# A change to a kernel

A Trainium2 kernel in raw Bass. Each change is traced through the code before it is run; then its result is given, and at the end why.

## The inputs

From the reference program:

~~~python
D_MODEL = 1024
BATCH = 1
SEQ = 512
DEPTH = 1
CONV_WIDTH = 512
CONV_KERNEL = 31
N_HEADS = 8
QK_NOPE_DIM = 64
QK_ROPE_DIM = 32
V_HEAD_DIM = 64
Q_LORA_RANK = 384
KV_LORA_RANK = 256
ROPE_THETA = 10000.0
Q_BLOCK = 128
QK_HEAD_DIM = QK_NOPE_DIM + QK_ROPE_DIM
MLA_WIDTH = N_HEADS * V_HEAD_DIM
D_FF = 2816
FFN_KERNEL = 3
N_BRANCHES = 2
NORM_EPS = 1e-6
IN_SPLITS = (2 * CONV_WIDTH, Q_LORA_RANK, KV_LORA_RANK, QK_ROPE_DIM, N_BRANCHES * D_MODEL)
D_IN = 2 * CONV_WIDTH + Q_LORA_RANK + KV_LORA_RANK + QK_ROPE_DIM + N_BRANCHES * D_MODEL
ATT_HEADS = 8
ATT_HEAD_DIM = 128
KV_LATENT = 256
IDX_HEADS = 8
IDX_DIM = 64
TOPK_MAX = 256
ATT_SCALE = ATT_HEAD_DIM ** -0.5
INDEX_SCALE = (IDX_HEADS ** -0.5) * (IDX_DIM ** -0.5)
DN_HEADS = 8
DN_DK = 128
DN_DV = 128
CONV_WIDTH_2 = 4
CHUNK = 64
N_GROUPS = 4
EXPERTS_PER_GROUP = 8
N_EXPERTS = N_GROUPS * EXPERTS_PER_GROUP
EXPERT_TOPK = 2
EXPERT_FF = 512
MOE_BLOCK = 128
LN_EPS = 1e-5
RMS_EPS = 1e-6
N_IN = sum(COL_SIZES)
def setup_inputs(seed=0):
    out = dict(first_inputs(seed))
    for name, value in second_inputs(seed + 1).items():
        if name != "x":
            out[name + "_2"] = value
    return out
def setup_inputs(seed=0):
    import zlib
    import numpy as np
    out = dict(_drawn_inputs(seed))
    spreads = {}
    factors = {'norm1_g': 4.662,
     'conv_dw_b': 3.056,
     'conv_ln_g': 4.217,
     'conv_ln_b': 4.872,
     'b_conv_out': 3.364,
     'q_norm_g': 8.0,
     'kv_norm_g': 8.0,
     'norm2_g': 3.224,
     'ffn_dw_b': 3.06,
     'b_ada_2': 3.941,
     'kv_norm_g_2': 8.0,
     'dn_norm_g_2': 26.552}
    for name, (base, spread) in spreads.items():
        noise = np.random.default_rng([zlib.crc32(name.encode()), seed]).standard_normal(out[name].shape)
        drawn = base * np.exp(spread * noise) if base else spread * noise
        out[name] = jnp.asarray(drawn.astype(out[name].dtype))
    for name, factor in factors.items():
        out[name] = (out[name] * factor).astype(out[name].dtype)
    return out
~~~

## The kernel

This version passes the check below. Parts that the changes do not touch are left out, as marked.

~~~python
from contextlib import ExitStack
import numpy as np
import concourse.bass as bass
from concourse import mybir
ACT = mybir.ActivationFunctionType
ALU = mybir.AluOpType
AX = mybir.AxisListType
F32 = mybir.dt.float32
I32 = mybir.dt.int32
BF16 = mybir.dt.bfloat16
U32 = mybir.dt.uint32
P = 128
S = 512
# ... lines 14 to 37 left out
class Plan:
# ... lines 39 to 70 left out
    def pair(self, first, second, blocks, between=lambda: None):
# ... lines 72 to 75 left out
        for j, (name, i, engine) in enumerate((first, second)):
            self.pair_of[name, i] = len(self.pair_at)
            self.job(name, i, engine, shared=(at, CHUNK), bank=bank + j)
            if j == 0:
                between()
# ... lines 81 to 212 left out
def experts_array(inputs):
    gate, up = inputs["w_gate_2"][0], inputs["w_up_2"][0]
    half = EF // 2
    both = np.concatenate([gate[:, :, :half], up[:, :, :half], gate[:, :, half:], up[:, :, half:]], axis=2)
# ... lines 217 to 227 left out
def down_array(inputs):
# ... lines 229 to 231 left out
    for g, (half, tile) in {A11: (0, 0), A12: (1, 0), A21: (0, 1), A22: (1, 1)}.items():
        out[:, g] = w[half, :, :, :, tile].transpose(2, 1, 0, 3)
# ... lines 234 to 274 left out
class Core:
    def __init__(self, nc, ctx, plan, args):
# ... lines 277 to 285 left out
        self.arena = self.sb("arena", [P, ARENA])
# ... lines 287 to 290 left out
        rows = nc.dram_tensor("expert_rows", [NB * SLOTS, D], F32, kind="Internal").ap()
# ... lines 292 to 300 left out
    def sem(self, name):
        if name not in self.sems:
            self.sems[name] = self.ctx.enter_context(self.nc.semaphore(name))
        return self.sems[name]
# ... lines 305 to 324 left out
    def put_away(self, name, i):
        who, value = self.plan.emptied[name, i]
        return self.sem("emptied_" + who), value
    def landed(self, at):
# ... lines 329 to 466 left out
def weight_sums(c, v, n):
# ... lines 468 to 470 left out
    v.wait_ge(*c.landed(at))
# ... lines 472 to 502 left out
def pair_opens(c, pe, h, fresh):
# ... lines 504 to 506 left out
    if fresh:
        half = c.ones[:, :].bitcast(BF16)
        pe.matmul(c.bank(*h.second), half[:, 0:P], half.unsqueeze(1).to_broadcast([P, 2, 2 * P]), start=True, stop=True)
    pe.wait_ge(*c.landed(h.at))
# ... lines 511 to 556 left out
def first_pe(c, pe):
# ... lines 558 to 566 left out
    def gemm(name, i, rhs, tiles, ready=None, since=0):
# ... lines 568 to 570 left out
        for k in range(tiles):
            if k == 0 or (at + k) % CHUNK == 0:
                pe.wait_ge(*c.landed(at + k))
# ... lines 574 to 607 left out
    for t in range(TT):
        pe.wait_ge(*c.bank_free("v", t))
        bank = c.bank("v", t)
        pe.wait_ge(*c.landed(c.plan.first["v", t]))
# ... lines 612 to 684 left out
def first_act(c, a):
# ... lines 686 to 693 left out
    used = [0]
    def squares(source, tiles, before=lambda k: None, tables=False):
        for k in range(tiles):
# ... lines 697 to 699 left out
            if k >= 4:
                used[0] += 1
                a.wait_ge(c.sem("squares_used"), used[0])
            a.activation(sq[:, k % 4, :], source(k), ACT.Square).then_inc(c.sem("squares"), 1)
        used[0] += tiles - 1 - max(tiles - 4, 0)
# ... lines 705 to 707 left out
        a.activation(rstd if out is None else out, bank, ACT.Sqrt, bias=eps, scale=1.0 / width) \
# ... lines 709 to 729 left out
    used[0] += 2
# ... lines 731 to 739 left out
    used[0] += 1
# ... lines 741 to 845 left out
def first_dve(c, v):
# ... lines 847 to 872 left out
    for part in (6.28125, 0.0019340515136718750, 1.2556138e-6):
        v.scalar_tensor_tensor(ang, turns, -part, ang, ALU.mult, ALU.add)
# ... lines 875 to 995 left out
    for t in range(DT):
# ... lines 997 to 1004 left out
        last = k == 3
        left, right = mg[:, t, 0:HALF_S], mg[:, t, HALF_S:S]
        if t < 4:
            m = v.tensor_tensor(t1[:, k, :], right, left, ALU.subtract)
            if last:
                m.then_inc(c.sem("moving_sums"), 1)
        else:
            m = v.tensor_tensor(t3[:, k, :], right, mg[:, k, HALF_S:S], ALU.subtract)
            if last:
                m.then_inc(c.sem("moving_sums"), 1)
            m = v.tensor_tensor(t2[:, k, :], right, t1[:, k, :], ALU.subtract)
            if last:
# ... lines 1017 to 1019 left out
            if last:
# ... lines 1021 to 1143 left out
NE, NG, EG, EF = 32, 4, 8, 512
# ... lines 1145 to 1163 left out
BLK = 32
# ... lines 1165 to 1185 left out
def plan_second(p):
# ... lines 1187 to 1292 left out
    p.job("rank", 0, "dve", bank=RANK_BANK)
# ... lines 1294 to 1322 left out
def sums(c, pe, name, tiles, source, counted, squares, used=True):
# ... lines 1324 to 1330 left out
def second_pe(c, pe):
# ... lines 1332 to 1339 left out
    def gemm(name, i, rhs, tiles, ready=None):
# ... lines 1341 to 1343 left out
        for k in range(tiles):
            if k == 0 or (at + k) % CHUNK == 0:
                pe.wait_ge(*c.landed(at + k))
# ... lines 1347 to 1363 left out
    for t in range(TT):
        pe.wait_ge(*c.bank_free("sm", t))
        bank = c.bank("sm", t)
        pe.wait_ge(*c.landed(c.plan.first["sm", t]))
# ... lines 1368 to 1388 left out
    for i in range(2 * TT):
# ... lines 1390 to 1392 left out
        pe.wait_ge(*c.landed(c.plan.first["vh", i]))
# ... lines 1394 to 1557 left out
    def out_gemm(i):
# ... lines 1559 to 1561 left out
        for k in range(DT):
            if DT * k % CHUNK == 0:
                pe.wait_ge(*c.landed(at + DT * k))
# ... lines 1565 to 1576 left out
    def router(t):
        pe.wait_ge(*c.bank_free("rt", t))
        bank, turned = c.bank("rt", t), h3_turned(c, t)
        pe.wait_ge(c.sem("route_weights"), 16)
        for k in range(DT):
            if k % 4 == 0:
                pe.wait_ge(*c.put_away("ht", 2 * t + k // 4))
            m = pe.matmul(bank[:, 0:36], turned[:, k, :], c.route_w[:, k, :], start=k == 0, stop=k == DT - 1)
# ... lines 1585 to 1597 left out
    pe.wait_ge(*c.bank_free("rank", 0))
    ranks = c.bank("rank", 0)[:, 0:160].rearrange("p (t e) -> p t e", e=NE)
# ... lines 1600 to 1607 left out
def second_act(c, a):
# ... lines 1609 to 1615 left out
    sem = c.sem
# ... lines 1617 to 1699 left out
    def compact(b):
# ... lines 1701 to 1703 left out
        for r in range(0, P, BLK):
            last = a.activation(out[r:r + BLK, 4 * b:4 * b + 4, :], m[r:r + BLK, :, r:r + BLK], ACT.Copy)
        last.then_inc(sem("compacted"), 1)
    def expand(b):
# ... lines 1708 to 1710 left out
        for at, of in ((Y0_, YC_), (X0_, XC_)):
            out = c.view(at + 512 * (b % 2), 4, P)
            blocks = c.view(of, BLK, 32).rearrange("p s h -> p h s")
            for r in range(0, P, BLK):
                last = a.activation(out[r:r + BLK, :, r:r + BLK], blocks[r:r + BLK, 4 * b:4 * b + 4, :], ACT.Copy)
        last.then_inc(sem("expanded"), 1)
    a.wait_ge(*c.put_away("o2", n - 1))
    for i, t in enumerate(DC_ORDER):
# ... lines 1719 to 1721 left out
        if i == 8:
            for half in range(2):
                a.wait_ge(c.sem(f"x_spilled{half}"), 32)
# ... lines 1725 to 1828 left out
def second_dve(c, v):
# ... lines 1830 to 1834 left out
    sm, sem = c.small, c.sem
# ... lines 1836 to 1923 left out
    cum, last = sm[:, CUM_S:CUM_S + 32], sm[:, LAST_S:LAST_S + 32]
# ... lines 1925 to 1934 left out
    def part(rows, b):
# ... lines 1936 to 1954 left out
    def query_products(b):
# ... lines 1956 to 1961 left out
        v.tensor_tensor(part(q, b), part(q, b), decay_view(c, b).rearrange("p (j q) -> p j q", j=4), ALU.mult) \
# ... lines 1963 to 1985 left out
    for i, t in enumerate(DC_ORDER):
# ... lines 1987 to 2000 left out
        if i == 4:
            v.wait_ge(*c.put_away("G", 0))
            v.tensor_tensor(sm[:, ET_S:ET_S + 32], last, cum, ALU.subtract).then_inc(sem("powers"), 1)
# ... lines 2004 to 2031 left out
    def merge_32(pair):
# ... lines 2033 to 2036 left out
        for b in pair:
            v.wait_ge(*c.finished("vt", b))
            bank = c.bank("vt", b)
            v.tensor_tensor(part(v_, b), wide(bank), per_head(BV_S, b), ALU.mult).then_inc(c.emptied("dve", "vt", b), 1)
# ... lines 2041 to 2053 left out
    for t in range(TT):
        pair, ahead = (2 * t, 2 * t + 1), (2 * t + 2, 2 * t + 3)
        v.drain()
        for b in pair if t else ():
            v.wait_ge(*c.finished("kS", b))
            bank = c.bank("kS", b)
            for j in range(4):
                rows = part(v_, b)[:, j, :]
# ... lines 2062 to 2067 left out
        for b in pair if t + 1 < TT else ():
            v.wait_ge(*c.finished("kt", b))
            bank = c.bank("kt", b)
            v.tensor_tensor(part(k_, b), wide(bank), per_head(ET_S, b), ALU.mult).then_inc(c.emptied("dve", "kt", b), 1)
# ... lines 2072 to 2148 left out
    for t in range(TT):
        mean, rstd = sm[:, MV_S + 2 * t:MV_S + 2 * t + 1], sm[:, RSTD_S + t:RSTD_S + t + 1]
        for f in range(2):
            part = slice(512 * f, 512 * f + 512)
            v.wait_ge(*c.finished("wo2", 2 * t + f))
            bank = c.bank("wo2", 2 * t + f)
            v.tensor_tensor(htok[:, t, part], bank, gate1[:, part], ALU.mult).then_inc(c.emptied("dve", "wo2", 2 * t + f), 1)
            v.drain()
            v.tensor_tensor(z[:, t, part], z[:, t, part], htok[:, t, part], ALU.add)
            v.drain()
            v.bn_stats(stats[:, t, f, :], z[:, t, part])
# ... lines 2160 to 2162 left out
        for f in range(2):
            part = slice(512 * f, 512 * f + 512)
            v.scalar_tensor_tensor(htok[:, t, part], z[:, t, part], mean, gs[:, part], ALU.subtract, ALU.mult)
# ... lines 2166 to 2168 left out
        for f in range(2):
            part = slice(512 * f, 512 * f + 512)
            v.scalar_tensor_tensor(htok[:, t, part], htok[:, t, part], rstd, bs[:, part], ALU.mult, ALU.add) \
# ... lines 2172 to 2182 left out
def second_pool(c, g):
# ... lines 2184 to 2204 left out
    for half in range(2):
        g.wait_ge(c.sem(f"x_spilled{half}"), 32)
# ... lines 2207 to 2256 left out
    for side in range(2):
# ... lines 2258 to 2318 left out
LASTG_S = 264
# ... lines 2320 to 2322 left out
def route_dve(c, v):
# ... lines 2324 to 2371 left out
    v.wait_ge(*c.finished("rank", 0))
    bank = c.bank("rank", 0)
    rank, total = bank[:, 0:TT * NE].rearrange("p (t e) -> p t e", t=TT), bank[:, TT * NE:TT * NE + NE]
    here = c.small[:, HERE_S:HERE_S + TT * NE].rearrange("p (t e) -> p t e", t=TT)
    v.scalar_tensor_tensor(here, T(RT_SEL, TT, NE), APART, rank, ALU.mult, ALU.add)
# ... lines 2377 to 2387 left out
    v.scalar_tensor_tensor(pos, rank, float(SLOTS), nb.unsqueeze(1).to_broadcast([P, TT, NE]), ALU.is_ge, ALU.mult)
    v.drain()
    v.tensor_tensor(pos, pos, rank, ALU.add).then_inc(c.emptied("dve", "rank", 0), 1)
# ... lines 2391 to 2404 left out
    gates = c.small[:, GATE_S:GATE_S + 8].rearrange("p (k t) -> p k t", k=2)
    zg, den = T(RT_S + 16, TT), T(RT_S + 20, TT)
    red(zg, T(RT_EXP, TT, NG), ALU.add)
    v.tensor_scalar(den, ex[:, 16:20], 1.0, None, ALU.add)
    v.drain()
    tt(den, den, zg, ALU.mult)
    v.reciprocal(gates[:, 0, :], den)
    v.drain()
    tt(gates[:, 1, :], gates[:, 0, :], ex[:, 16:20], ALU.mult)
    last = c.small[:, LASTG_S:LASTG_S + TT * LAST].rearrange("p (t e) -> p t e", t=TT)
    for k, at in enumerate((RT_OH1, RT_OH2)):
        tt(T(RT_X + 64 * k, TT, LAST), T(at, TT, NE)[:, :, NE - LAST:],
           gates[:, k, :].unsqueeze(2).to_broadcast([P, TT, LAST]), ALU.mult)
    tt(last, T(RT_X, TT, LAST), T(RT_X + 64, TT, LAST), ALU.add)
    be = T(RT_BE, OVER + 1)
    x = r[0:1, RT_X:RT_X + OVER * NE].rearrange("p (a b) -> p a b", a=OVER)
    tt(x, end[0:1].unsqueeze(1).to_broadcast([1, OVER, NE]),
       T(RT_BLK, OVER)[0:1].unsqueeze(2).to_broadcast([1, OVER, NE]), ALU.is_le)
    red(be[0:1, 0:OVER], x, ALU.add)
    v.tensor_scalar(be[0:1, 0:OVER], be[0:1, 0:OVER], float(NE - 1), None, ALU.min)
    v.tensor_copy(be[0:1, OVER:OVER + 1], end[0:1, NE - 1:NE])
    v.drain()
    v.tensor_copy(c.small[0:1, BLK_S:BLK_S + OVER + 1].bitcast(I32), be[0:1]).then_inc(c.sem("blocks"), 1)
    residual(c, v, TT - 1)
def pair_slots(c, p):
    here = c.small[:, HERE_S:HERE_S + TT * NE].rearrange("p (t e) -> p t e", t=TT)[:, :, 2 * p:2 * p + 2]
    slot = c.small[:, SLOT_S:SLOT_S + SLOTS].unsqueeze(1).unsqueeze(1)
    return (c.view(XS_, TT, 2, SLOTS), slot.to_broadcast([P, TT, 2, SLOTS]),
            here.unsqueeze(3).to_broadcast([P, TT, 2, SLOTS]))
def slots_of_pair(c, v, p):
    if p:
        v.wait_ge(c.sem("gathered"), 2 * p)
    v.tensor_tensor(*pair_slots(c, p), ALU.is_equal).then_inc(c.sem("slots"), 1)
def route_counts(c, g):
    r = c.route
    g.iota(r[:, RT_DESC:RT_DESC + 8], pattern=[[-1, 8]], base=8, channel_multiplier=0, allow_small_or_imprecise_dtypes=True)
    g.iota(r[:, RT_THR:RT_THR + 7], pattern=[[SLOTS, 7]], base=SLOTS, channel_multiplier=0,
           allow_small_or_imprecise_dtypes=True)
    g.iota(r[:, RT_HOME:RT_HOME + NE], pattern=[[SLOTS, NE]], base=0, channel_multiplier=0,
           allow_small_or_imprecise_dtypes=True)
    g.iota(r[:, RT_AWAY:RT_AWAY + NE], pattern=[[-SLOTS, NE]], base=SLOTS * (NE - 1), channel_multiplier=0,
           allow_small_or_imprecise_dtypes=True)
    g.iota(c.small[:, SLOT_S:SLOT_S + SLOTS], pattern=[[1, SLOTS]], base=int(APART), channel_multiplier=0,
           allow_small_or_imprecise_dtypes=True)
    g.memset(r[:, RT_SEL + 128:RT_SEL + 160], 0.0)
    g.iota(r[:, RT_BLK:RT_BLK + OVER], pattern=[[1, OVER]], base=0, channel_multiplier=0,
           allow_small_or_imprecise_dtypes=True)
    g.drain()
    g.memset(c.cons[:, 3:4], 0.0).then_inc(c.sem("counts"), 1)
def route_pool(c, g):
    g.wait_ge(c.sem("destinations"), 1)
    g.wait_ge(c.sem("zeroed"), 32)
    htok = c.view(HTOK_, TT, D)
    for k in range(2):
        for t in range(TT):
            i = FAR_S + 4 * k + t
            g.indirect_dma_start(
                out=c.xs_rows, out_offset=bass.IndirectOffsetOnAxis(ap=c.small[:, i:i + 1].bitcast(U32), axis=0),
                in_=htok[:, t, :], in_offset=None, bounds_check=NB * SLOTS - 1, oob_is_err=False) \
                .then_inc(c.sem("scattered"), 16)
HALF = EF // 2
XS_ = QE_
XST_ = XS_ + 512
HB_ = XST_ + 4 * 512
assert HB_ + 2 * HALF <= MSK_ + 8 * P
SG_ = RT_
HT_ = SG_ + 2 * HALF
YO_ = HT_ + 2 * HALF
GR_ = YO_ + 3 * 512
MID = NE // 2
LAST = 2
GT_, GSEL_ = Q_ + 2 * D, Q_ + 3 * D
OVER_TURNED, OVER_HIDDEN, OVER_OUT = 2, 1, MID % 3
TOGETHER = 4
GU_BANK, Y_BANK, T_BANK, H_BANK = 0, 2, 4, 6
RANK_BANK = H_BANK
assert GR_ + 512 <= ARENA
def expert_place(c, n, part):
    i = 3 * (n % 3) + part
    if i < 4:
# ... lines 2485 to 2491 stand in the diff
        if turned:
            pe.wait_ge(*turned(part))
        pe.wait_ge(*landed(part))
        for k in range(4):
            d = 4 * part + k
            row = xsT[:, d % 4, d // 4 * SLOTS:(d // 4 + 1) * SLOTS]
            for side in range(2):
# ... lines 2499 to 2504 stand in the diff
    w = expert_place(c, n, 2).rearrange("p (f h n) -> p f h n", f=4, h=2)
    for f in range(4):
        row = hT[:, f % 2, f // 2 * SLOTS:(f // 2 + 1) * SLOTS]
        for side in range(2):
            m = pe.matmul(out[side * SLOTS:(side + 1) * SLOTS], row, w[:, f, side, :], start=f == 0, stop=f == 3)
    m.then_inc(last, 1)
def expert_turn(c, pe, source, bank, n, last):
    for k in range(n):
        m = pe.transpose(c.ps[:, bank, k * P:(k + 1) * P], source[:, k * P:(k + 1) * P], c.ident[:, :])
    m.then_inc(last, 1)
def over_rows(c):
    return c.view(XS_, 512)
def turned_view(c, b):
    return c.view(XST_ + b * 512, 4, P)
def hidden_view(c, b):
    return c.view(HB_ + b * HALF, HALF)
def hidden_turned_view(c, b):
    return c.view(HT_ + b * HALF, 2, P)
def over_count(c, engine):
    engine.wait_ge(c.sem("blocks"), 1)
    return engine.value_load(c.small[0:1, BLK_S + OVER:BLK_S + OVER + 1].bitcast(I32), min_val=0, max_val=OVER)
def over_blocks(engine, used, body):
    with engine.Fori(0, OVER // TOGETHER) as i:
        with engine.If(i * TOGETHER < used):
            for j in range(TOGETHER):
                body(i * TOGETHER + j)
def slot_rows(blocks, n):
    return blocks[n].rearrange("s (h n) -> h s n", h=2)
def load_expert(c, sp, n, part):
    sp.dma_start(expert_place(c, n, part), c.args["experts"][n, part]).then_inc(c.sem(f"expert{part}_{n % 3}"), 16)
def first_experts(c, sp):
    sp.wait_ge(*c.finished("P1", 2 * TT - 1))
    load_expert(c, sp, 1, 1)
def experts_sp(c, sp):
    def load(n, part):
        load_expert(c, sp, n, part)
    sp.wait_ge(*c.finished("ba", DT - 1))
    load(2, 0)
    sp.wait_ge(*c.finished("bd", DT - 1))
    load(0, 0)
    load(0, 1)
    sp.wait_ge(*c.put_away("bd", DT - 1))
    load(1, 2)
    sp.wait_ge(*c.finished("wo2", 2 * TT - 1))
    load(0, 2)
    load(1, 0)
    load(2, 1)
    sp.wait_ge(*c.finished("rt", TT - 1))
    sp.wait_ge(c.sem("residual"), TT)
    load(2, 2)
    def body(i):
        e = sp.value_load(c.small[0:1, bass.ds(i + BLK_S, 1)].bitcast(I32), min_val=0, max_val=NE - 1)
        sp.wait_ge(c.sem("over_free"), i + 1)
        sp.wait_ge(c.sem("down_done"), MID)
        sp.wait_ge(c.sem("gathered"), MID + 2)
        sp.wait_ge(c.sem("slots"), MID // 2 + 2)
        sp.wait_ge(c.sem("scattered"), 16 * 2 * TT)
        for part in range(3):
            sp.dma_start(expert_place(c, MID - 1, part),
                         c.args["experts"][bass.ds(e, 1), part].rearrange("a p n -> (a p) n")) \
                .then_inc(c.sem("over_weights"), 16)
        for side in range(2):
            sp.dma_start(over_rows(c)[side * SLOTS:(side + 1) * SLOTS],
                         c.xs_blocks[bass.ds(i + NE, 1)].rearrange("a s (h n) -> h (a s) n", h=2)[side]) \
                .then_inc(c.sem("over_weights"), 16)
    for n in range(3, NE):
        if n == MID + 2:
            over_blocks(sp, over_count(c, sp), body)
            sp.wait_ge(c.sem("over_done"), 1)
        sp.wait_ge(c.sem("half_done"), n - 2)
        load(n, 0)
        sp.wait_ge(c.sem("gate_up_done"), n - 2)
        load(n, 1)
        sp.wait_ge(c.sem("down_done"), n - 2)
        load(n, 2)
def experts_pe(c, pe):
    def gather(p, side):
        slots, htok = c.view(XS_, TT, P), c.view(HTOK_, TT, D)
        pe.wait_ge(c.sem("slots"), p + 1)
        if p:
            pe.wait_ge(c.sem("rows_copied"), 4 * (p - 1) + 2 * side + 2)
        for k in range(4):
            d = 4 * side + k
            for t in range(TT):
                m = pe.matmul(c.ps[:, T_BANK + side, k * P:(k + 1) * P], htok[:, t, d * P:(d + 1) * P], slots[:, t, :],
                              start=t == 0, stop=t == TT - 1)
        m.then_inc(c.sem("gathered"), 1)
    def turn_last():
        pe.wait_ge(c.sem("slots"), NE // 2 + LAST)
        for e in range(LAST):
            slots = c.view(GSEL_ + 512 * e, TT, P)
            for t in range(TT):
                m = pe.transpose(c.ps[:, T_BANK + e, t * P:(t + 1) * P], slots[:, t, :], c.ident[:, :])
            m.then_inc(c.sem("turned"), 1)
    def add_sum(t):
        pe.wait_ge(c.sem("early_sums"), t + 1)
        for side in range(2):
            pe.matmul(c.ps[:, SUM_BANK[t] + side, :], c.ident[:, :], c.view(Z_ + t * D, 2, 512)[:, side, :],
                      start=True, stop=False)
    def add_last(t):
        for side in range(2):
            pe.wait_ge(c.sem("output_read"), NE + side)
            m = pe.matmul(c.ps[:, SUM_BANK[t] + side, :], c.view(GT_ + 512 * side, 512)[:, t * P:(t + 1) * P],
                          c.view(YO_ + 512 * side, 512), start=False, stop=True)
        m.then_inc(c.sem("down_done"), 1)
    def down(n):
        pe.wait_ge(c.sem(f"expert2_{n % 3}"), 16 * (n // 3 + 1))
        pe.wait_ge(c.sem("hidden_copied"), n + 1)
        if n >= 2:
            pe.wait_ge(c.sem("output_read"), n - 1)
        expert_down(c, pe, n, n % 2, hidden_turned_view(c, n % 2), c.sem("down_done"))
    def body(i):
        pe.wait_ge(c.sem("over_weights"), 80 * i + 80)
        pe.wait_ge(c.sem("rows_copied"), 2 * MID + 2)
        expert_turn(c, pe, over_rows(c), T_BANK, 4, c.sem("over_turned"))
        pe.wait_ge(c.sem("over_turned_copied"), i + 1)
        pe.wait_ge(c.sem("hidden"), MID + 1)
        expert_products(c, pe, MID - 1, 0, turned_view(c, OVER_TURNED), lambda part: (c.sem("over_weights"), 80 * i + 80),
                        c.sem("over_gate_up"))
        pe.wait_ge(c.sem("over_hidden"), i + 1)
        pe.wait_ge(c.sem("hidden_copied"), MID - 1)
        expert_turn(c, pe, hidden_view(c, OVER_HIDDEN), H_BANK, 2, c.sem("over_hidden_turned"))
        pe.wait_ge(c.sem("over_hidden_copied"), i + 1)
# ... lines 2628 to 2647 stand in the diff
            gather(n // 2 + 1, n % 2)
        pe.wait_ge(c.sem("hidden"), n + 1)
        if n >= 2:
            pe.wait_ge(c.sem("hidden_copied"), n - 1)
        expert_turn(c, pe, hidden_view(c, n % 2), H_BANK + n % 2, 2, c.sem("hidden_turned"))
    pe.wait_ge(c.sem("turned_copied"), LAST)
    down(NE - 1)
    for t in range(TT):
        add_sum(t)
        add_last(t)
def experts_act(c, a):
    def rows(p, side):
        a.wait_ge(c.sem("gathered"), 2 * p + side + 1)
        if p >= 2:
            a.wait_ge(c.sem("gate_up_done"), 2 * p - 2)
        bank = c.ps[:, T_BANK + side, :].rearrange("p (k e s) -> p k e s", k=4, e=2)
        for e in range(2):
            a.activation(turned_view(c, (2 * p + e) % 4)[:, :, side * SLOTS:(side + 1) * SLOTS], bank[:, :, e, :],
                         ACT.Copy).then_inc(c.sem("rows_copied"), 1)
    def body(i):
        a.wait_ge(c.sem("over_turned"), i + 1)
        a.activation(c.view(XST_ + OVER_TURNED * 512, 512), c.ps[:, T_BANK, :], ACT.Copy) \
            .then_inc(c.sem("over_turned_copied"), 1)
        a.wait_ge(c.sem("over_gate_up"), i + 1)
        a.wait_ge(c.sem("hidden"), MID + 1)
        a.activation(c.view(SG_, HALF), c.ps[:, GU_BANK, 0:HALF], ACT.Silu).then_inc(c.sem("over_silu"), 1)
    for side in range(2):
        rows(0, side)
    used = over_count(c, a)
    for n in range(NE):
        a.wait_ge(c.sem("gate_up_done"), n + 1)
        if n >= 2:
            a.wait_ge(c.sem("hidden"), n - 1)
        a.activation(c.view(SG_ + n % 2 * HALF, HALF), c.ps[:, GU_BANK + n % 2, 0:HALF], ACT.Silu) \
            .then_inc(c.sem("silu"), 1)
        if n == MID:
            over_blocks(a, used, body)
        if n + 2 < NE:
            rows(n // 2 + 1, n % 2)
    for e in range(LAST):
        a.wait_ge(c.sem("turned"), e + 1)
        a.activation(c.view(GT_ + 512 * e, 512), c.ps[:, T_BANK + e, :], ACT.Copy).then_inc(c.sem("turned_copied"), 1)
def experts_dve(c, v):
    def body(i):
        v.wait_ge(c.sem("over_silu"), i + 1)
        v.wait_ge(c.sem("hidden_turned"), MID)
        v.tensor_tensor(hidden_view(c, OVER_HIDDEN), c.view(SG_, HALF), c.ps[:, GU_BANK, HALF:EF], ALU.mult) \
            .then_inc(c.sem("over_hidden"), 1)
        v.wait_ge(c.sem("over_hidden_turned"), i + 1)
        v.wait_ge(c.sem("down_done"), MID - 1)
        v.tensor_copy(c.view(HT_, HALF), c.ps[:, H_BANK, 0:HALF]).then_inc(c.sem("over_hidden_copied"), 1)
        v.tensor_tensor(*pair_slots(c, MID // 2 + 1), ALU.is_equal)
        v.drain()
        v.wait_ge(c.sem("over_down"), i + 1)
        v.wait_ge(c.sem(f"stored_rows{OVER_OUT}"), 32 * len(range(OVER_OUT, MID, 3)))
        v.wait_ge(c.sem("output_free"), i + 1)
        v.tensor_tensor(c.view(YO_ + OVER_OUT * 512, 512), c.ps[:, Y_BANK, :], c.view(GR_, 512), ALU.mult) \
            .then_inc(c.sem("over_output"), 1)
    v.wait_ge(c.sem("gate_row"), 32)
    used = over_count(c, v)
    slots_of_pair(c, v, 1)
    for n in range(NE):
        if n and n % 2 == 0 and n + 2 < NE:
            slots_of_pair(c, v, n // 2 + 1)
        v.wait_ge(c.sem("silu"), n + 1)
        if n >= 2:
            v.wait_ge(c.sem("hidden_turned"), n - 1)
        v.tensor_tensor(hidden_view(c, n % 2), c.view(SG_ + n % 2 * HALF, HALF), c.ps[:, GU_BANK + n % 2, HALF:EF],
                        ALU.mult).then_inc(c.sem("hidden"), 1)
        if n == NE - 1:
            output_last(c, v, n - 1)
        elif n:
            output(c, v, n - 1)
        if n == MID:
            over_blocks(v, used, body)
        v.wait_ge(c.sem("hidden_turned"), n + 1)
        if n >= 2:
            v.wait_ge(c.sem("down_done"), n - 1)
        v.tensor_copy(c.view(HT_ + n % 2 * HALF, HALF), c.ps[:, H_BANK + n % 2, 0:HALF]) \
            .then_inc(c.sem("hidden_copied"), 1)
        if n == NE - LAST:
            last_slots(c, v)
    early_sum(c, v, 0)
    output_last(c, v, NE - 1)
    for t in range(1, TT):
        early_sum(c, v, t)
def last_slots(c, v):
    here = c.small[:, HERE_S:HERE_S + TT * NE].rearrange("p (t e) -> p t e", t=TT)
    gate = c.small[:, LASTG_S:LASTG_S + TT * LAST].rearrange("p (t e) -> p t e", t=TT)
    slot = c.small[:, SLOT_S:SLOT_S + SLOTS].unsqueeze(1).to_broadcast([P, TT, SLOTS])
    v.wait_ge(c.sem("gathered"), NE)
    for side in range(2):
        for e in range(LAST):
            n = NE - LAST + e
            out = c.view(GSEL_ + 512 * side, TT, 2, SLOTS)[:, :, 1 - side if e == 0 else side, :]
            v.tensor_tensor(out, slot, here[:, :, n:n + 1].to_broadcast([P, TT, SLOTS]), ALU.is_equal)
            v.drain()
            m = v.tensor_tensor(out, out, gate[:, :, e:e + 1].to_broadcast([P, TT, SLOTS]), ALU.mult)
        m.then_inc(c.sem("slots"), 1)
def output_last(c, v, n):
    v.wait_ge(c.sem("down_done"), n + 1)
    for side in range(2):
        if n == NE - LAST:
            v.wait_ge(c.sem(f"stored_rows{side}"), 32 * len(range(side, NE - LAST, 3)))
        r = slice(side * SLOTS, (side + 1) * SLOTS)
        m = slice((1 - side) * SLOTS, (2 - side) * SLOTS) if n == NE - LAST else r
        o = v.tensor_tensor(c.view(YO_ + 512 * side, 512)[m], c.ps[r, Y_BANK + n % 2, :], c.view(GR_, 512)[r], ALU.mult)
        if n == NE - 1 or side == 1:
            o.then_inc(c.sem("output_read"), 1)
def early_sum(c, v, t):
    gates = c.small[:, GATE_S:GATE_S + 8].rearrange("p (k t) -> p k t", k=2)
    z = c.view(Z_ + t * D, D)
    v.wait_ge(c.sem(f"gathered{t}"), 16)
    v.scalar_tensor_tensor(z, c.view(Y0_ROWS + t * D, D), gates[:, 0, t:t + 1], c.view(XTOK_, TT, D)[:, t, :],
                           ALU.mult, ALU.add)
    v.drain()
    v.wait_ge(c.sem(f"gathered{4 + t}"), 16)
    v.scalar_tensor_tensor(z, c.view(Y1_ROWS + t * D, D), gates[:, 1, t:t + 1], z, ALU.mult, ALU.add) \
        .then_inc(c.sem("early_sums"), 1)
def output(c, v, n):
# ... lines 2768 to 2774 left out
def experts_pool(c, g):
    def body(i):
        g.wait_ge(c.sem("over_output"), i + 1)
        g.sem_inc(c.sem("over_free"), 1)
        for side in range(2):
# ... lines 2780 to 2783 left out
    for n in range(NE):
        if n == MID:
            g.sem_inc(c.sem("output_free"), 1)
            g.sem_inc(c.sem("over_free"), 1)
            over_blocks(g, over_count(c, g), body)
# ... lines 2789 to 2792 left out
        for side in range(2):
# ... lines 2794 to 2932 left out
~~~

## The check

Each version is built for the chip and then run in the instruction-level simulator with its race detector on. The run must end, and the outputs must be finite and agree with the reference within bounds. A version can fail by a data race, a semaphore race, a deadlock, NaN or inf, wrong values, a read of memory that it has not written, or a refusal by the build. The simulator fills memory that was never written with NaN and refuses most reads of bytes that still belong to an earlier tile. The race detector takes semaphore waits and drains, with what follows from them, as order. Queue order serves between TensorE's matmuls and transposes, except in the row-tile case below; on another engine it does not order a compute instruction's write after an earlier compute instruction's read, whatever the distance. It also counts as data races, when nothing orders them, two engines on one PSUM bank and 32-partition quadrant, reads included; two matmuls from different row tiles of one tiling mode into one bank and quadrant; and two Pool instructions in which different Q7 cores both read or both write the same 16 partitions, the cores being counted from each operand's start partition. A wait on an engine's compute instruction covers its earlier compute instructions. Most reads of SBUF or PSUM bytes last written under another tensor's name are refused, padding included.

## Change 1, to the kernel above

~~~diff
--- before.py
+++ after.py
@@ -2485,7 +2485,7 @@
         o = (2, 3, 0, 1)[i] * PART * P
         return c.ring[:, o:o + PART * P]
     return c.view((X_, BA_ + 4096, K_, V_, H_)[i - 4], PART * P)
-def expert_products(c, pe, n, b, xsT, landed, last, turned=None, half=None):
+def expert_products(c, pe, n, b, xsT, landed, last, turned=None, half=None, between=None):
     out = c.ps[:, GU_BANK + b, :]
     for part in range(2):
         w = expert_place(c, n, part).rearrange("p (k h n) -> p k h n", k=4, h=2)
@@ -2499,6 +2499,8 @@
                 m = pe.matmul(out[side * SLOTS:(side + 1) * SLOTS], row, w[:, k, side, :], start=d == 0, stop=d == DT - 1)
         if part == 0 and half:
             m.then_inc(half, 1)
+            if between:
+                between()
     m.then_inc(last, 1)
 def expert_down(c, pe, n, b, hT, last):
     out = c.ps[:, Y_BANK + b, :]
@@ -2628,20 +2630,20 @@
         pe.wait_ge(c.sem("output_read"), MID - 1)
         expert_down(c, pe, MID - 1, 0, hidden_turned_view(c, 0), c.sem("over_down"))
         pe.wait_ge(c.sem("over_output"), i + 1)
-    for side in range(2):
-        gather(0, side)
-    pe.wait_ge(*c.put_away("rank", 0))
-    used = over_count(c, pe)
+    gather(0, 0)
     for n in range(NE):
         if n >= 2:
             pe.wait_ge(c.sem("hidden"), n - 1)
         expert_products(c, pe, n, n % 2, turned_view(c, n % 4),
                         lambda part: (c.sem(f"expert{part}_{n % 3}"), 16 * (n // 3 + 1)), c.sem("gate_up_done"),
-                        lambda part: (c.sem("rows_copied"), 4 * (n // 2) + 2 * part + n % 2 + 1), c.sem("half_done"))
+                        lambda part: (c.sem("rows_copied"), 4 * (n // 2) + 2 * part + n % 2 + 1), c.sem("half_done"),
+                        None if n else lambda: gather(0, 1))
         if n:
             down(n - 1)
+        else:
+            pe.wait_ge(*c.put_away("rank", 0))
         if n == MID:
-            over_blocks(pe, used, body)
+            over_blocks(pe, over_count(c, pe), body)
         if n == NE - 1:
             turn_last()
         if n + 2 < NE:
~~~

### Trace

1. Hunks in order.
   - Hunk 1 adds `between=None` at the end of `expert_products`.
   - Hunk 2 calls `between()` after `m.then_inc(half, 1)` when `part == 0`.
   - Hunk 3 keeps `gather(0, 0)` ahead of the loop and moves `gather(0, 1)` (bank `T_BANK + 1` = 5, semaphore `gathered`) into expert 0. It moves the wait `put_away("rank", 0)` to just after expert 0's products, and moves PE's `over_count` (wait on `blocks`, load of `BLK_S + OVER`) to `n == MID` = 16.

2. Python binding. The call passes `c, pe, n, b, xsT, landed, last, turned, half, between`, so the tenth argument is `between`. The expression `None if n else lambda: gather(0, 1)` gives the lambda only for n = 0. The call in `body` passes neither `half` nor `between`, so the new branch is skipped there. Inside `gather` the name `m` is local, so the final `m.then_inc(last, 1)` still lands on the d = 7, side 1 product.

3. Does the first trip hang?
   - PE: `gather(0, 0)` waits `slots` >= 1, fills bank 4 and raises `gathered` to 1.
   - ACT: `rows(0, 0)` waits `gathered` >= 1, makes two copies and takes `rows_copied` to 2.
   - PE: expert 0, part 0 waits `rows_copied` >= 4*0 + 0 + 0 + 1 = 1 and `expert0_0` >= 16. The load is `load(0, 0)` in `experts_sp`, queued behind `finished("bd", DT - 1)`, an earlier event.
   - PE: `half_done` becomes 1, then `gather(0, 1)` waits `slots` >= 1 (already true) and raises `gathered` to 2.
   - ACT: `rows(0, 1)` takes `rows_copied` to 3 and 4.
   - PE: part 1 waits 4*0 + 2*1 + 0 + 1 = 3. It is met.

   No wait in this chain looks forward to a later PE instruction.

4. Can DVE or ACT block that chain? DVE's first wait on PE here is in `slots_of_pair(c, v, 1)`, `gathered` >= 2, met in the middle of expert 0 without any DVE action after the first `slots` increment. ACT's `over_count(c, a)` comes after both `rows(0, side)` calls and needs `blocks`, which `route_dve` raises with no printed wait on `gathered`. The place where pair 0's slots are built is left out, but `gather(0, 0)` waited for the same value before the change. After products, PE waits `put_away("rank", 0)`, a DVE increment in `route_dve` ahead of `blocks`. The chain ends.

5. Values of n = 0 onward. `expert_turn` waits `hidden` >= 1; ACT's silu follows `gate_up_done` >= 1, and DVE's product follows `silu` >= 1. Then `gather(1, 0)` waits `slots` >= 2 and `rows_copied` >= 4*0 + 0 + 2 = 2. At n = 1, `gather(1, 1)` waits 4. At n = 16, `gather(9, 0)` waits 4*8 + 2 = 34. At n = 29, the last gather is `gather(15, 1)`. The order of `gathered` increments is unchanged: (0,0), (0,1), (1,0), and so on, so every waiter's threshold means the same gather as before.

6. Does `gather(0, 1)` spoil expert 0's open accumulation? Expert 0 accumulates in bank `GU_BANK` = 0, with `start=d == 0`. The gather writes bank 5, starting its own groups with `start=t == 0`. The Trainium skill's PSUM page limits the clearing of has-written bits to the 2 KiB bank of the output, so bank 0's sums survive. The gathers contract over 128 partitions, and the expert products split only the output partitions (column halves), so no two row tiles are involved.

7. Does the moved rank wait leave bank 6 exposed? DVE reads rank from `RANK_BANK = H_BANK` = 6; the last printed read is `v.tensor_tensor(pos, pos, rank, ALU.add)`, which carries the increment. PE's first new write to bank 6 is `expert_turn(..., H_BANK + n % 2, ...)` at n = 0. The `else: pe.wait_ge(*c.put_away("rank", 0))` stands before it in PE's queue. Expert products at n = 0 write bank 0 and the gathers banks 4 and 5, so nothing touches bank 6 early.

8. Bank 0 is now written before the rank wait and before `blocks`. Could an older reader of bank 0 still be running? ACT's earlier reads are covered by `rows_copied` >= 1, since a wait on an engine's compute instruction covers its earlier compute instructions. DVE's reads up to pair 0's slot comparison are covered by `slots` >= 1. Between that comparison and `blocks`, the printed DVE lines read PSUM only through `bank = c.bank("rank", 0)`, that is, bank 6; the rest work on `r`, `ex` and `c.small`. Lines 2377–2387 and 2391–2404 are partly left out, so the verdict rests on the printed ones. `residual(c, v, TT - 1)` follows `blocks` and was never covered by it.

9. What did PE's early `blocks` wait order for others? `SG_ = RT_`, so ACT's first silu overwrites the routing area that DVE reads until its `blocks` copy. Formerly PE's wait stood ahead of `gate_up_done`. ACT has its own: `used = over_count(c, a)` precedes the loop, so the write follows `blocks` still. `HT_` and `HB_` are written by DVE after `silu`, hence behind ACT's wait too. SP's reload `load(3, 0)` takes `half_done` >= 1 and overwrites only expert 0's part 0, whose readers are finished by that increment; SP has also waited `residual` >= TT.

10. Slots and tokens. `gather(0, 1)` reads `XS_` later than before. The overwriter is pair 1 on DVE, behind `gathered` >= 2, which the last matmul of this gather raises. Part 0 of expert 0 reads only the side 0 columns of `turned_view(c, 0)` because `d // 4` = 0, and `rows_copied` >= 1 covers the e = 0 copy of side 0. Part 1 reads side 1, behind 3. Nothing unwritten is read.

11. The late `over_count`. At n = 16 PE waits `blocks` >= 1, long met, then loads the same word with bounds 0 to OVER. DVE wrote the word with the `blocks` copy, and no printed line rewrites it. Pool does exactly that call inside its own loop at MID. Semaphores keep one incrementing engine each (`gathered` and `half_done` PE, `rows_copied` ACT), so no wait gains a second way of being met.

12. Weighing: no fault is found. The riskiest new access is expert 0's write of bank 0 ahead of the rank and `blocks` waits; it is closed by `rows_copied` >= 1 with `slots` >= 1. The runner-up, the routing area under `SG_`, is closed by ACT's own `used = over_count(c, a)`. The remaining doubt lies in left-out routing lines. The forecast is that the version passes.

Verdict before the run: it passes the check (chance of passing: 90 in 100).

### Result

The version passed the check.

## Why change 1 passed

A near version failed with a data race:

~~~text
RaceCondition: Single-core race (core 0)
WRITE(arena) without proper synchronization with prior op READ(arena) which is DVE instruction #1761, but this WRITE is only synchronized with DVE instructions through #1740.
Prior Instruction I-12965 : DVE TensorTensor out=[dt.float32@small_set+488:[[578, 128], [1, 4]]] in=[dt.float32@small_set+484:[[578, 128], [1, 4]], dt.float32@arena_set+32032:[[35000, 128], [1, 4]]] op=AluOpType.mult 
Current Instruction I-9219 : ACT Activation wait:S[gate_up_done]>=1 out=[dt.float32@arena_set+31872:[[35000, 128], [1, 256]]] in=[dt.float32@banks_set:[[4096, 128], [1, 256]], 0, 1, 0] func=ActivationFunctionType.Silu  update:S[silu]++1
~~~

From that version to this one:

~~~diff
--- before.py
+++ after.py
@@ -2676,4 +2676,5 @@
     for side in range(2):
         rows(0, side)
+    used = over_count(c, a)
     for n in range(NE):
         a.wait_ge(c.sem("gate_up_done"), n + 1)
@@ -2683,5 +2684,5 @@
             .then_inc(c.sem("silu"), 1)
         if n == MID:
-            over_blocks(a, over_count(c, a), body)
+            over_blocks(a, used, body)
         if n + 2 < NE:
             rows(n // 2 + 1, n % 2)
~~~

ACT's first Silu writes `c.view(SG_ + n % 2 * HALF, HALF)`, and `SG_ = RT_` places it over the routing area that DVE still reads until `blocks`. The change moves PE's `over_count` to `n == MID`, so `gate_up_done` >= 1 no longer implies `blocks`. What remains is ACT's own `used = over_count(c, a)` ahead of its loop; its first line is `engine.wait_ge(c.sem("blocks"), 1)`.

The near version lacks exactly that: its `over_count(c, a)` stands inside `if n == MID`. Its message pairs the ACT Activation that waits only for `gate_up_done` >= 1 with DVE TensorTensor #1761. The Silu writes arena 31872 to 32127; the DVE operation reads 32032 to 32035. By its shape that read is likely `tt(gates[:, 1, :], gates[:, 0, :], ex[:, 16:20], ALU.mult)`, which precedes the `blocks` increment. The write was ordered with DVE only through #1740.

The rule comes from the message and the stated check: only semaphore waits and drains, with what follows from them, order the accesses of two engines. The kernel before the change also had PE's early `used = over_count(c, pe)` ahead of `gate_up_done`, so it was covered twice.

The trace in hindsight. The forecast was right. Step 9 decided it: it names `SG_ = RT_`, the lost PE wait and "`used = over_count(c, a)` precedes the loop", which is the very line that the near version moved. Step 5 lists `expert_turn` before `gather(1, 0)`, while the printed loop calls `gather(n // 2 + 1, n % 2)` ahead of the wait on `hidden`; its values stand.

Step 12 ranks bank 0 above this area; the near run shows a race only in the arena, and a bank 0 race was not run. Steps 4 and 8 rested partly on left-out lines: where pair 0's slots are built and the gaps in `route_dve`. The pass settles for the simulator that expert 0's write of bank 0 races with no earlier reader and that the order of waits ends. It settles nothing about the chip.

To carry over. When a semaphore wait is moved later on one engine, list the other engines that inherited it through that engine's increments, and check that each one overwriting a reused buffer is still behind such a wait before its first write, its own or one inherited through another engine's increment.
